# A change to a kernel

A Trainium2 kernel in Tile. Each change is traced through the code before it is run; then its result is given, and at the end why.

## The inputs

From the reference program:

~~~python
D_MODEL = 1024
BATCH = 1
SEQ = 1024
DEPTH = 2
CHUNK = 64
N_MIXERS = 2
N_RWKV = (DEPTH + 1) // 2
N_SSM = DEPTH // 2
RWKV_HEAD = 64
RWKV_HEADS = D_MODEL // RWKV_HEAD
DECAY_LORA = 64
AAA_LORA = 64
GATE_LORA = 160
GN_EPS = 64e-5
SSM_GROUP = 16
SSM_GROUPS = D_MODEL // SSM_GROUP
SSM_STATE = 64
D_FF = 4 * D_MODEL
DN_ALPHA = (2.0 * DEPTH) ** 0.25
DN_BETA = (8.0 * DEPTH) ** -0.25
LN_EPS = 1e-5
kernel_name = "rwkv7_s5_interleaved_deepnorm_trunk"
~~~

The reference program's inputs, by name, type and shape:

~~~text
x: float32 [1, 1024, 1024]
ln_g: float32 [4, 1024]
ln_b: float32 [4, 1024]
rw_mu: float32 [1, 6, 1024]
rw_w0: float32 [1, 1024]
rw_w1: float32 [1, 1024, 64]
rw_w2: float32 [1, 64, 1024]
rw_a0: float32 [1, 1024]
rw_a1: float32 [1, 1024, 64]
rw_a2: float32 [1, 64, 1024]
rw_g1: float32 [1, 1024, 160]
rw_g2: float32 [1, 160, 1024]
rw_k_k: float32 [1, 1024]
rw_k_a: float32 [1, 1024]
rw_r_k: float32 [1, 16, 64]
rw_wr: float32 [1, 1024, 1024]
rw_wk: float32 [1, 1024, 1024]
rw_wv: float32 [1, 1024, 1024]
rw_wo: float32 [1, 1024, 1024]
rw_lnx_g: float32 [1, 1024]
rw_lnx_b: float32 [1, 1024]
s5_a_re: float32 [1, 64, 64]
s5_a_im: float32 [1, 64, 64]
s5_log_dt: float32 [1, 64]
s5_b_re: float32 [1, 64, 64, 16]
s5_b_im: float32 [1, 64, 64, 16]
s5_c_re: float32 [1, 64, 16, 64]
s5_c_im: float32 [1, 64, 16, 64]
s5_d: float32 [1, 1024]
s5_w_glu: float32 [1, 1024, 2048]
mlp_w1: float32 [2, 1024, 4096]
mlp_w2: float32 [2, 4096, 1024]
~~~

## The kernel

This version passes the check below. Parts that the changes do not touch are left out, as marked.

~~~python
import math
from contextlib import ExitStack, contextmanager
import concourse.bass as bass
import concourse.tile as tile
from concourse import mybir
from concourse.masks import make_identity
F32 = mybir.dt.float32
F32R = mybir.dt.float32r
AF = mybir.ActivationFunctionType
ALU = mybir.AluOpType
AX = mybir.AxisListType
PSUM = bass.MemoryType.PSUM
DRAM = bass.MemoryType.DRAM
C = 1024
T = 1024
HT = 512
KT = 8
L = 64
KB2 = 2
INS1 = 12
INS2 = 13
VSH = (-1, 2, 2, 4, 64)
INS3 = 12
PACE = None
LN1R = -1
WO0R = 99000
S5R = 99500
LNG = (1, 3, 5)
LNT = (2, 5)
TB = 2
LN8R = 400000
MIXR = 100
W0B = 5
ARB = 5
GB = (2, 3, 4)
GV = True
AEN = (0, 0, 0, 0)
SEN = False
KBB = 2
KTB = 4
OB = 2
GTB = 1
LGB = 1
GWT = 'sq'
RK = (6000, 3000, 1000, 2500, 2000, 7000, 2600)
PB = 3
STB = 3
EB = (1, 1, 1, 1, (), 1)
GNG = (0, 0)
XM0 = False
G1L = True
WLG = (3, (), 0, 1)
STO = ()
STE = "scalar"
MIX0R = 1500
EVB = 4
LNU = (6,)
VM = ((0, 1, 3), (1, 3))
DECAY = math.exp(-0.5)
ALPHA = math.sqrt(2.0)
GN_EPS = 64e-5
LN_EPS = 1e-5
PV = ["mu0", "mu1", "mu2", "mu3", "mu4", "mu5", "w0", "a0", "k_k", "k_a", "r_k",
      "g0", "g1", "g2", "g3", "b0", "b1", "b2", "b3", "d"]
def trunk(ctx, tc, A):
    nc = tc.nc
    V, S, G, PE, SP = nc.vector, nc.scalar, nc.gpsimd, nc.tensor, nc.sync
    cp = ctx.enter_context(tc.tile_pool(name="cp", bufs=1))
    dr = ctx.enter_context(tc.tile_pool(name="dr", bufs=1, space=DRAM))
    wp = ctx.enter_context(tc.tile_pool(name="wp", bufs=3))
    ap = ctx.enter_context(tc.tile_pool(name="ap", bufs=1))
    tp = ctx.enter_context(tc.tile_pool(name="tp", bufs=2))
    pd = ctx.enter_context(tc.tile_pool(name="pd", bufs=3, space=PSUM))
    pl = ctx.enter_context(tc.tile_pool(name="pl", bufs=1, space=PSUM))
    pa = ctx.enter_context(tc.tile_pool(name="pa", bufs=2, space=PSUM))
    pc = ctx.enter_context(tc.tile_pool(name="pc", bufs=2, space=PSUM))
    @contextmanager
    def rank(base):
        keep = tc.cur_priority
        tc.cur_priority = base
        yield
        tc.cur_priority = keep
    kctx = ctx.enter_context(ExitStack())
    kp = kctx.enter_context(tc.tile_pool(name="kp", bufs=1))
    ident = cp.tile([128, 128], F32, name="ident")
    make_identity(nc, ident)
    pv = cp.tile([128, len(PV), KT], F32, name="pv")
    SP.dma_start(pv, A["pv"])
    pvh = kp.tile([128, 2, KT], F32, name="pvh")
    V.tensor_scalar(pvh, pv[:, 6:8], 0.5, None, op0=ALU.mult)
    kam = kp.tile([128, KT], F32, name="kam")
    V.tensor_scalar(kam, pv[:, PV.index("k_a")], -1.0, 1.0, op0=ALU.mult, op1=ALU.add)
    half = cp.tile([128, 1], F32, name="half")
    V.memset(half, 0.5)
    mum = kp.tile([128, 6, KT], F32, name="mum")
    V.tensor_scalar(mum, pv[:, 0:6], -1.0, 1.0, op0=ALU.mult, op1=ALU.add)
    def vec(n, k):
        i = PV.index(n)
        return pv[:, i, k : k + 1]
    ones_c = cp.tile([128, 128], F32, name="ones_c")
    V.memset(ones_c, 1.0 / C)
    hsel = kp.tile([128, 2], F32, name="hsel")
# ... lines 103 to 105 left out
    rksel = kp.tile([128, KT, 2], F32, name="rksel")
# ... lines 107 to 110 left out
    cmask = kp.tile([128, 8, L], F32, name="cmask")
    V.memset(cmask, 1.0)
    V.memset(cmask[:, :, 0:1], 0.0)
    sel = cp.tile([128, 2, 64], F32, name="sel")
    V.tensor_copy(sel, ident.rearrange("p (n e) -> p e n", e=2))
    mhalf = cp.tile([128, 64], F32, name="mhalf")
    V.memset(mhalf, -0.5)
    esum = kp.tile([128, 8], F32, name="esum")
    V.tensor_reduce(esum, ident.rearrange("p (b u) -> p b u", u=16), axis=AX.X, op=ALU.add)
    emask = kp.tile([128, 2], F32, name="emask")
    V.tensor_reduce(emask, esum.rearrange("p (b e) -> p e b", e=2), axis=AX.X, op=ALU.add)
    amask = kp.tile([128, 1, 2, L], F32, name="amask")
    V.memset(amask, 1.0)
    for p0 in (0, 64):
        for j, base in ((0, -1), (1, 0)):
# ... lines 126 to 129 left out
            )
    def split(src, hi, lo, e=None):
        S.copy(hi, src)
        (e or V).tensor_sub(lo, src, hi.bitcast(F32))
    def turn(out, x, idt, upper):
        if upper:
            PE.matmul(out, x, idt, start=True, stop=True)
        else:
            PE.transpose(out, x, idt)
    nw = [0]
    low = {}
    def wload(src, kt, n, key=None):
        step = 512 // n
        out = []
        for k0 in range(0, kt, step):
            kept = low.get((key, k0)) if key else None
            raw = wp.tile([128, step, n], F32, tag="wraw", name="wraw", bufs=2)
            SP.dma_start(raw, src[:, k0 : k0 + step])
            hi = wp.tile([128, step, n], F32R, tag="whi", name="whi")
            lo = wp.tile([128, step, n], F32R, tag="wlo", name="wlo")
            nw[0] += 1
            if kept is not None:
                SP.dma_start(lo.bitcast(F32).rearrange("p k n -> p (k n)"), kept)
                S.copy(hi, raw)
            else:
                split(raw, hi, lo, G if nw[0] % WLG[0] in WLG[1] and WLG[2] <= nw[0] < WLG[3] else V)
                if key:
                    low[key, k0] = dr.tile([128, 512], F32, name=f"low{len(low)}")
                    SP.dma_start(low[key, k0], lo.bitcast(F32).rearrange("p k n -> p (k n)"))
            out += [(hi[:, k], lo[:, k]) for k in range(step)]
        return out
    def inorder(prods):
        for x, y in zip(prods, prods[1:]):
            tc.add_manual_dep(y.ins, x.ins.name, mybir.DependencyInfo(
                mybir.DependencyClass.NoSync, mybir.DependencyReason.DATA), reason="order")
    bulk, hops = [], []
    ST = getattr(nc, STE)
    def mmb(p, w, x, **kw):
        bulk.append((PE.matmul(p, w, x, **kw).ins, x.shape[-1]))
    def mm3(p, whi, wlo, xh, xl, first, last):
        mmb(p, whi, xh, start=first, stop=False)
        mmb(p, whi, xl, start=False, stop=False)
        mmb(p, wlo, xh, start=False, stop=last)
    def pace(first, pauses, step):
        at, lim = 0, []
        for m, names in enumerate(hops):
            at += first if m == 0 else pauses[m - 1]
            for nm in names:
                lim.append((at, nm))
                at += step[m]
        done, j = 0, -1
        for ins, n in bulk:
            while j + 1 < len(lim) and lim[j + 1][0] <= done:
                j += 1
            if j >= 0 and done < at:
                tc.add_manual_dep(ins, lim[j][1], mybir.DependencyInfo(
                    mybir.DependencyClass.NoSync, mybir.DependencyReason.DATA), reason="pace")
            done += n
    def dense(p, w, xs):
        n = len(xs)
        for k in range(n):
            mm3(p, w[k][0], w[k][1], xs[k][0], xs[k][1], k == 0, k == n - 1)
    def optile(H, hl):
        if H == 1:
            return sp.tile([128, HT], F32R, tag="oB" + hl, name="oB" + hl, bufs=8)
        return ap.tile([128, HT], F32R, tag="oA" + hl, name="oA" + hl, bufs=8)
    def operand(src, H=0, e=None):
        h, l = optile(H, "h"), optile(H, "l")
        split(src, h, l, e)
        return h, l
    def psd():
        return pd.tile([128, HT], F32, tag="d", name="d")
    names = ["r", "k", "sg", "a", "g", "y"]
    scr = {n: dr.tile([C, T], F32, name="s_" + n) for n in names}
    scr["v"] = dr.tile([T, C], F32, name="s_v")
    carry_p = kp.tile([128, 3], F32, name="carry_p")
    pick = kp.tile([128, 2, 128], F32, name="pick")
# ... lines 207 to 209 left out
    def rwkv_proj(H):
        t0 = H * HT
        xs = []
        def wraw(nm, k0):
            w = wp.tile([128, 4, 128], F32, tag="wraw", name="wsc", bufs=2)
            SP.dma_start(w, A[nm][:, k0 : k0 + 4])
            return w
        first = []
        for k in range(KT):
            t = ap.tile([128, HT + 1], F32, tag="xs", name="xs", bufs=8)
            if H == 0:
                V.memset(t[:, 0:1], 0.0)
                SP.dma_start(t[:, 1:], A["xT"][k * 128 : (k + 1) * 128, 0:HT])
                if k == 0:
                    first = [wraw("wa1", k0) for k0 in (0, 4)]
            else:
                SP.dma_start(t, A["xT"][k * 128 : (k + 1) * 128, t0 - 1 : t0 + HT])
            xs.append(t)
        def spare(tag, n, bufs, pool=kp):
            t = pool.tile([128, n, HT], F32R, tag=tag, name="oS", bufs=bufs)
            return [t[:, k] for k in range(n)]
        def spare0():
            t = spare("vsa", 2, 2) + spare("vsa", 2, 2)
            for _ in range(4):
                t += spare("kbt", 1, KTB)
            t += [stash[:, k, l] for k in (1, 2, 3) for l in range(2)]
            t += spare("o", 1, OB) + spare("o", 1, OB)
            return [(t[2 * k], t[2 * k + 1]) for k in range(KT)]
        def mixes(j, dst=None):
            for k in range(KT):
                m = tp.tile([128, HT], F32, tag="m", name="m")
# ... lines 241 to 243 left out
                else:
                    m2 = tp.tile([128, HT], F32, tag="ev", name="m2", bufs=EVB)
# ... lines 246 to 264 left out
        def scaled(nm, parts):
            p = psd()
            n = 128 // len(parts)
            for k0 in range(0, KT, 4):
# ... lines 269 to 272 left out
                hi = wp.tile([128, 4, 128], F32R, tag="whi", name="whi")
                lo = wp.tile([128, 4, 128], F32R, tag="wlo", name="wlo")
# ... lines 275 to 278 left out
        def shifted(nm, ci, js):
            p1 = scaled(nm, [mum[:, j] for j in js])
            p2 = scaled(nm, [pv[:, j] for j in js])
            e = tp.tile([128, HT], F32, tag="ev", name="e2", bufs=EVB)
            S.copy(e, p2)
            hd = tp.tile([128, HT], F32, tag="ev", name="hd", bufs=EVB)
# ... lines 285 to 291 left out
        def half_sigmoid(t):
            S.activation(t, t, AF.Identity, bias=half, scale=0.5)
        hd = shifted("wa1", 0, (1, 4))
        S.activation(hd[0:64], hd[0:64], AF.Tanh)
        if H == 0:
            stash = ap.tile([128, 2 * KB2, 2, HT], F32R, tag="q", name="stash", bufs=1)
# ... lines 298 to 302 left out
        def gate_c():
            p = scaled("g1c", [mum[:, 5], pv[:, 5]])
            e = tp.tile([128, HT], F32, tag="ev", name="e2", bufs=EVB)
# ... lines 306 to 313 left out
            hd = tp.tile([128, HT], F32, tag="ev", name="hd", bufs=EVB)
# ... lines 315 to 319 left out
        def gate_a():
            hd = shifted("g1a", 1, (5,))
            S.activation(hd, hd, AF.Tanh, scale=0.5)
            half_sigmoid(hd)
            split(hd, *gx)
        for f in ((gate_a, gate_c) if G1L else (gate_c, gate_a)):
            f()
        def store_out(out, n, e):
            (ST if out in STO else SP).dma_start(scr[out][n * 128 : (n + 1) * 128, t0 : t0 + HT], e)
        w2, wg = [None], [None, None]
        def rates(n):
# ... lines 331 to 337 left out
            for j, out in ((0, "sg"), (1, "a")):
                e = tp.tile([128, HT], F32, tag="ev", name="ev", bufs=EVB)
# ... lines 340 to 342 left out
        def gate(n):
            if n % 4 == 0:
                wg[0] = wload(A["g2a"][:, n // 4], 4, 128, f"g2a{n}")
                rawb = wp.tile([128, 512], F32, tag="wraw", name="w2raw", bufs=2)
                SP.dma_start(rawb, A["g2b"][:, n * 128 : n * 128 + 512])
                wg[1] = wp.tile([128, 512], F32R, tag="whi", name="w2st")
# ... lines 349 to 354 left out
            e = tp.tile([128, HT], F32, tag="ev", name="ev", bufs=EVB)
            S.copy(e, p)
            store_out("g", n, e)
        def square(wn, out, xm, n):
            p = psd()
            w = [x for k0 in (0, 4) for x in wload(A[wn][n][:, k0 : k0 + 4], 4, 128, f"{wn}{n}-{k0}")]
            dense(p, w, xm)
            e = tp.tile([128, HT], F32, tag="ev", name="ev", bufs=EVB)
            S.copy(e, p)
            store_out(out, n, e)
        def squares(wn, out, xm, n):
            pp = [psd(), psd()]
            for k0 in (0, 4):
                ws = [wload(A[wn][n + j][:, k0 : k0 + 4], 4, 128, f"{wn}{n + j}-{k0}") for j in range(2)]
                for k in range(4):
                    for j in range(2):
                        mm3(pp[j], *ws[j][k], *xm[k0 + k], k0 + k == 0, k0 + k == KT - 1)
            for j in range(2):
                e = tp.tile([128, HT], F32, tag="ev", name="ev", bufs=EVB)
                S.copy(e, pp[j])
                store_out(out, n + j, e)
# ... lines 376 to 407 left out
        for cb in range(4):
# ... lines 409 to 421 left out
            for h in range(2):
                e = tp.tile([128, 2, 256], F32, tag="ev", name="evv", bufs=EVB)
# ... lines 424 to 430 left out
    NC, NP = 4, 4
# ... lines 432 to 436 left out
    def elem(m):
        D = Unit()
        D.m, D.H, D.q, D.t0 = m, m // 4, m % 2, (m // 2) * 256
        D.KB, D.AR, D.o, D.vsa = [], [], {}, {}
        D.bo = kp.tile([128, NC, NP], F32, tag="bo", name="bo", bufs=3)
        D.PL = kp.tile([128, NC, NP], F32, tag="PL", name="PL", bufs=3)
        for j in range(2):
            n0 = 4 * D.q + 2 * j
            ld = {}
            for nm in ("k", "sg", "a", "r"):
                t = kp.tile([128, 512], F32, tag="ld" + nm, name="ld" + nm, bufs=EB[3] if nm in EB[4] else 1)
# ... lines 448 to 451 left out
            def v3(t):
                return t.rearrange("p (c l) -> p c l", l=L)
            def per(i):
                return slice(256 * i, 256 * i + 256)
            def ci(t):
                return t[:, :, 2 * j : 2 * j + 2].rearrange("p c i -> p i c")
            sq = kp.tile([128, HT], F32, tag="sq", name="sq", bufs=EB[0])
            kk = kp.tile([128, HT], F32, tag="kk", name="kk", bufs=EB[1])
# ... lines 460 to 462 left out
            ps = pa.tile([128, HT], F32, tag="a", name="pss")
            for tt in range(4):
                PE.matmul(ps[:, tt * 2 : tt * 2 + 2], sq[:, tt * 128 : (tt + 1) * 128], hsel, start=True, stop=True)
            rn = kp.tile([128, 8], F32, tag="rn", name="rn", bufs=2)
# ... lines 467 to 470 left out
            pn = pa.tile([128, HT], F32, tag="a", name="pn")
# ... lines 472 to 475 left out
            E = kp.tile([128, 8, L + 1], F32, tag="E", name="E", bufs=EB[5])
# ... lines 477 to 480 left out
            kf = kp.tile([128, HT], F32, tag="kf", name="kf", bufs=EB[2])
# ... lines 482 to 485 left out
            ar = kp.tile([128, 8, 2, L], F32, tag="AR", name="AR", bufs=ARB)
            kb = kp.tile([128, 8, 2, L], F32, tag="KB", name="KB", bufs=KBB)
# ... lines 488 to 495 left out
            pb = pa.tile([128, HT], F32, tag="a", name="pb")
# ... lines 497 to 505 left out
    def amat(D):
        shp = [128, 2, NC, NP, 2, L]
        if D.m in (1, 3, 5):
            at = ap.tile(shp, F32, tag="q", name="AT2", bufs=1)
        else:
            at = kp.tile(shp, F32, tag="AT", name="AT", bufs=1)
        D.at = at
        for j in range(2):
            for c2 in range(2):
                pp = [pa.tile([128, 2, 2, 128], F32, tag="a", name="pA") for h in range(2)]
# ... lines 516 to 527 left out
    def kbtrans(D):
        D.kbt = {}
        for j in range(2):
            for c2 in range(2):
                p = pc.tile([128, 2, 2, 128], F32, tag="c", name="pT")
                for cc in range(2):
                    for i in range(2):
                        PE.transpose(p[:, cc, i], D.KB[j][:, 4 * i + 2 * c2 + cc].rearrange("p j l -> p (j l)"), ident)
                t = kp.tile([128, 2, 2, 128], F32, tag="kbt", name="kbt", bufs=KTB)
                S.copy(t, p)
                D.kbt[j, c2] = t
    def invert(D):
        at = D.at
        xa = kp.tile([128, 32, 32], F32, tag="xa", name="xa", bufs=1)
        x1 = kp.tile([128, 2, 16, 32], F32, tag="x1", name="x1", bufs=1)
        tmp = x1[:, 0].rearrange("p u j -> p (u j)")
        blk = x1[:, 1]
        xh = pl.tile([128, HT], F32, tag="l", name="xh")
        xv = xh.rearrange("p (t j) -> p t j", t=32)
        xt = kp.tile([128, 16, L], F32, tag="XT", name="XT", bufs=2)
# ... lines 548 to 568 left out
        pv1 = pl2 = pl.tile([128, HT], F32, tag="l", name="pv1").rearrange("p (u j) -> p u j", u=16)
# ... lines 570 to 591 left out
    def pct(name):
        return pc.tile([128, HT], F32, tag="c", name=name)[:, 0:256].rearrange("p (i v) -> p i v", i=NP)
    def chain(D, half):
        q, AR, at, xt = D.q, D.AR, D.at, D.xt
        if half == 0:
            hops.append([])
        vsa = kp.tile([128, 2, 2, NP, 64], F32, tag="vsa", name="vsa", bufs=2)
# ... lines 599 to 604 left out
        if st is None:
            st = kp.tile([128, NP, 64], F32, tag="st", name="st", bufs=STB)
            V.memset(st, 0.0)
        o = kp.tile([128, 2, NP, 64], F32, tag="o", name="o", bufs=OB)
        for cl in range(2):
            c = 2 * half + cl
            hop = []
            def arc(i, k):
                return AR[i // 2][:, 4 * (i % 2) + c, k]
# ... lines 614 to 618 left out
            R = o[:, cl]
# ... lines 620 to 629 left out
            stn = kp.tile([128, NP, 64], F32, tag="st", name="st", bufs=STB)
# ... lines 631 to 643 left out
    def gnorm(D, half):
        def gwt(shape, name):
            if D.m < 4:
                return tp.tile(shape, F32, tag="la", name=name, bufs=2)
            return kp.tile(shape, F32, tag=GWT, name=name, bufs=1)
# ... lines 649 to 652 left out
        sm = kp.tile([128, 8], F32, tag="sm", name="sm", bufs=2)
        V.tensor_reduce(sm, og, axis=AX.X, op=ALU.add)
# ... lines 655 to 658 left out
        vr = kp.tile([128, 8], F32, tag="sm", name="vr", bufs=2)
        V.tensor_reduce(vr, sq, axis=AX.X, op=ALU.add)
# ... lines 661 to 664 left out
        if half == 0:
            D.lg = kp.tile([128, 2, 256], F32, tag="lg", name="lg", bufs=LGB)
# ... lines 667 to 681 left out
        gt = kp.tile([128, NP, 128], F32, tag="gt", name="gt", bufs=GTB)
        SP.dma_start(gt, scr["g"][rows, t0 : t0 + 128].rearrange("(i p) t -> p i t", p=128))
        p = pc.tile([128, HT], F32, tag="c", name="py").rearrange("p (u h c l) -> p u h c l", u=2, h=2, c=2)
# ... lines 685 to 688 left out
        SP.dma_start(scr["y"][rows, t0 : t0 + 128].rearrange("(i p) t -> p i t", p=128), gt)
    def run(gen):
        for _ in gen:
            pass
# ... lines 693 to 704 left out
        last = None
# ... lines 706 to 744 left out
    def htile(H):
        if H == 0:
            return ap.tile([128, HT + 1], F32, tag="xs", name="hA", bufs=8)[:, 0:HT]
        return sp.tile([128, HT], F32, tag="hB", name="hB", bufs=8)
    def layer_norm(h, gi, H, split_out=True):
        g, b = f"g{gi}", f"b{gi}"
        def lt(name, tag="la"):
            return tp.tile([128, HT], F32, tag=tag, name=name, bufs=2)
        def plt(name):
            return pl.tile([128, HT], F32, tag="l", name=name)
        a, b2 = lt("sa"), lt("sb")
        G.tensor_add(a, h[0], h[1])
        G.tensor_add(a, a, h[2])
        V.tensor_add(b2, h[3], h[4])
        for t in h[5:7]:
            V.tensor_add(b2, b2, t)
        V.tensor_add(b2, b2, h[7])
        V.tensor_add(a, a, b2)
        pm = plt("pm")
        PE.matmul(pm, ones_c, a, start=True, stop=True)
        for t in h:
            V.tensor_sub(t, t, pm)
        sa = [lt("sq0"), lt("sq1")]
        for k, t in enumerate(h):
            if k < 2:
                S.activation(sa[k], t, AF.Square)
            else:
                q = lt("sq", "m")
                S.activation(q, t, AF.Square)
                (G if k % 2 else V).tensor_add(sa[k % 2], sa[k % 2], q)
        V.tensor_add(sa[0], sa[0], sa[1])
        pq = plt("pq")
        for t in range(4):
            PE.matmul(pq[:, t : t + 1], sa[0][:, t * 128 : (t + 1) * 128], ones_c[:, 0:1], start=True, stop=True)
        rs = tp.tile([128, 4], F32, tag="rs", name="rs")
        V.tensor_scalar(rs, pq[:, 0:4], LN_EPS, None, op0=ALU.add)
        G.tensor_tensor(rs, rs, mhalf[:, 0:4], op=ALU.pow)
        rb = lt("rb").rearrange("p (t n) -> p t n", t=4)
        S.copy(rb, rs.unsqueeze(2).broadcast_to([128, 4, 128]))
        pr = plt("pr")
        for t in range(4):
            PE.transpose(pr[:, t * 128 : (t + 1) * 128], rb[:, t], ident)
        ops = []
        for k, t in enumerate(h):
            V.tensor_mul(t, t, pr)
            S.activation(t, t, AF.Identity, bias=vec(b, k), scale=vec(g, k))
            if split_out:
                ops.append(operand(t, H, G if k in LNG else V))
        return ops
    def last_norm(h, gi, c):
        g, b = f"g{gi}", f"b{gi}"
        HW = HT // 2
        cs = slice(HW * c, HW * c + HW)
        hc = [t[:, cs] for t in h]
        ab = tp.tile([128, 2, HW], F32, tag="la", name="sab", bufs=2)
        a, b2 = ab[:, 0], ab[:, 1]
        G.tensor_add(a, hc[0], hc[1])
        G.tensor_add(a, a, hc[2])
        V.tensor_add(b2, hc[3], hc[4])
        V.tensor_add(b2, b2, hc[5])
        pm = pl.tile([128, HT], F32, tag="l", name="pm")[:, 0:HW]
        parts = [a, b2, hc[6], hc[7]]
        for k, x in enumerate(parts):
            PE.matmul(pm, ones_c, x, start=k == 0, stop=k == 3)
        sab = tp.tile([128, 2, HW], F32, tag="la", name="sq01", bufs=2)
        for k, t in enumerate(hc):
            V.tensor_sub(t, t, pm)
            if k < 2:
                S.activation(sab[:, k], t, AF.Square)
            else:
                q = tp.tile([128, HT], F32, tag="m", name="sq")[:, 0:HW]
                S.activation(q, t, AF.Square)
                (G if k in LNT else V).tensor_add(sab[:, int(k in LNT)], sab[:, int(k in LNT)], q)
        pq = pl.tile([128, HT], F32, tag="l", name="pq")
        for t in range(2):
            for j in range(2):
                PE.matmul(pq[:, t : t + 1], sab[:, j, t * 128 : (t + 1) * 128], ones_c[:, 0:1], start=j == 0, stop=j == 1)
        rs = tp.tile([128, 4], F32, tag="rs", name="rs")[:, 0:2]
        V.tensor_scalar(rs, pq[:, 0:2], LN_EPS, None, op0=ALU.add)
        G.tensor_tensor(rs, rs, mhalf[:, 0:2], op=ALU.pow)
        rb = tp.tile([128, 4, 128], F32, tag="la", name="rb", bufs=2)
        S.copy(rb[:, 0:2], rs.unsqueeze(2).broadcast_to([128, 2, 128]))
        pr = pl.tile([128, HT], F32, tag="l", name="pr")
        for j in range(2):
            PE.transpose(pr[:, j * 128 : (j + 1) * 128], rb[:, j], ident)
        for k, t in enumerate(hc):
            V.tensor_mul(t, t, pr[:, 0:HW])
            if k in LNU:
                G.tensor_scalar(t, t, vec(g, k), vec(b, k), op0=ALU.mult, op1=ALU.add)
            else:
                S.activation(t, t, AF.Identity, bias=vec(b, k), scale=vec(g, k))
            SP.dma_start(A["out"][k * 128 : (k + 1) * 128, HT + HW * c : HT + HW * c + HW], t)
    def yload(H):
        ys = []
        for k in range(KT):
            y = tp.tile([128, HT], F32, tag="m", name="yl")
            SP.dma_start(y, scr["y"][k * 128 : (k + 1) * 128, H * HT : (H + 1) * HT])
            ys.append(operand(y, H))
        return ys
    def wo(H):
        t0 = H * HT
        ys = yload(H)
        hs = []
        for n in range(KT):
            p = psd()
            dense(p, wload(A["wo"][n], KT, 128), ys)
            h = htile(H)
            SP.dma_start(h, A["xT"][n * 128 : (n + 1) * 128, t0 : t0 + HT])
            V.scalar_tensor_tensor(h, h, ALPHA, p, op0=ALU.mult, op1=ALU.add)
            hs.append(h)
        return hs
    def mlp(i, H, h, xo):
        nb = 32 // KB2
        nw = 512 // KB2
        qs = {}
        def up(b):
            qs[b] = []
            for n in range(KB2):
                p = psd()
                dense(p, wload(A["mw1"][i, b * KB2 + n], KT, 128), xo)
                r = tp.tile([128, HT], F32, tag="ev", name="rl", bufs=EVB)
                S.activation(r, p, AF.Relu)
                G.tensor_mul(r, r, r)
                qt = qbuf[:, n + KB2 * (b % 2)]
                split(r, qt[:, 0], qt[:, 1])
                qs[b].append((qt[:, 0], qt[:, 1]))
        def down(b, cs=slice(0, HT)):
            for n2 in range(C // nw):
                w = wload(A["mw2"][i, b, n2], KB2, nw)
                for n in range(nw // 128):
                    p = psd()[:, cs]
                    dense(p, [(x[:, n * 128 : (n + 1) * 128], y[:, n * 128 : (n + 1) * 128]) for x, y in w],
                          [(x[:, cs], y[:, cs]) for x, y in qs[b]])
                    z = h[n2 * (nw // 128) + n][:, cs]
                    if b == 0:
                        V.scalar_tensor_tensor(z, z, ALPHA, p, op0=ALU.mult, op1=ALU.add)
                    else:
                        V.tensor_add(z, z, p)
        up(0)
        last = TB if i == 1 and H == 1 else 0
        for b in range(nb - last):
            if b + 1 < nb:
                up(b + 1)
            down(b)
            yield
        if last:
            for b in range(nb - last + 1, nb):
                up(b)
            for c in range(2):
                for b in range(nb - last, nb):
                    down(b, slice(256 * c, 256 * c + 256))
                yield
    def glu(H, h):
        ys = yload(H)
        for n in range(KT):
            p1, p2 = psd(), psd()
            dense(p2, wload(A["glu"][KT + n], KT, 128), ys)
            s = tp.tile([128, HT], F32, tag="ev", name="sgl", bufs=EVB)
            S.activation(s, p2, AF.Tanh, scale=0.5)
            G.tensor_scalar(s, s, 0.5, 0.5, op0=ALU.mult, op1=ALU.add)
            dense(p1, wload(A["glu"][n], KT, 128), ys)
            V.tensor_mul(s, s, p1)
            V.scalar_tensor_tensor(h[n], h[n], ALPHA, s, op0=ALU.mult, op1=ALU.add)
    SL = 8
    NSC = HT // SL
    tT = dr.tile([KT, 128, 2, 4, 128], F32, name="tT")
    tB = dr.tile([KT, 128, 4, 2, 128], F32, name="tB")
    tC = dr.tile([KT, 128, 4, 2, 128], F32, name="tC")
    def s5_tables():
        n = [0]
        def t32():
            n[0] += 1
            return pp.tile([128, 32], F32, name=f"q{n[0]}")
        pw = pp.tile([128, 2, 32, 9], F32, name="pw")
        dt, lr, li, mg, th, sn, cs, tq, tr = (t32() for _ in range(9))
        SP.dma_start(dt, A["s5ldt"])
        SP.dma_start(lr, A["s5are"])
# ... lines 922 to 927 left out
        MG = 12582912.0
        V.tensor_scalar(tq, th, 1.0 / (2 * math.pi), MG, op0=ALU.mult, op1=ALU.add)
        V.tensor_scalar(tq, tq, -MG, None, op0=ALU.add)
        c1 = 6.28125
        c2 = 0.0019350051879882812
        c3 = 2 * math.pi - c1 - c2
        for cc in (c1, c2, c3):
            V.scalar_tensor_tensor(th, tq, -cc, th, op0=ALU.mult, op1=ALU.add)
        V.tensor_scalar(th, th, 0.5, None, op0=ALU.mult)
        V.tensor_scalar(th, th, math.pi / 2, -math.pi / 2, op0=ALU.min, op1=ALU.max)
        S.activation(sn, th, AF.Sin)
        V.tensor_scalar(cs, th, -1.0, math.pi / 2, op0=ALU.mult, op1=ALU.add)
        V.tensor_scalar(cs, cs, math.pi, None, op0=ALU.min)
        S.activation(cs, cs, AF.Sin)
        V.tensor_mul(tq, sn, cs)
        V.tensor_mul(tr, sn, sn)
        V.tensor_scalar(tq, tq, 2.0, None, op0=ALU.mult)
        V.tensor_scalar(tr, tr, -2.0, 1.0, op0=ALU.mult, op1=ALU.add)
        V.memset(pw[:, 0, :, 0], 1.0)
        V.memset(pw[:, 1, :, 0], 0.0)
        V.tensor_mul(pw[:, 0, :, 1], mg, tr)
        V.tensor_mul(pw[:, 1, :, 1], mg, tq)
        for j in (1, 2, 4):
            sp_ = [128, 2, 32, j]
            w1, w2 = (pp.tile([128, 2, 32, 4], F32, tag=nm, name=nm, bufs=1)[:, :, :, 0:j] for nm in ("wx", "wy"))
# ... lines 953 to 957 left out
        for l in range(4):
# ... lines 959 to 962 left out
            else:
# ... lines 964 to 967 left out
                V.tensor_mul(im, re1, im1)
                V.tensor_scalar(im, im, 2.0, None, op0=ALU.mult)
            V.tensor_copy(aw[:, l, :, 1], re)
            V.tensor_scalar(bw[:, l, :, 0], im, -1.0, None, op0=ALU.mult)
        den, nr, cr, ci = mg, dt, cs, tr
        V.tensor_mul(den, lr, lr)
        V.tensor_mul(tq, li, li)
        V.tensor_add(den, den, tq)
        V.reciprocal(den, den)
        V.tensor_scalar(nr, pw[:, 0, :, 1], -1.0, None, op0=ALU.add)
        ni = pw[:, 1, :, 1]
        V.tensor_mul(cr, nr, lr)
# ... lines 980 to 986 left out
        kpads = [pp.tile([128, 4, 16, 16], F32, name=f"kpad{j}") for j in range(2)]
        for kpad in kpads:
            G.memset(kpad[:, :, 0:8], 0.0)
        bc = pp.tile([128, 2, 2, 32, 16], F32, name="bc")
# ... lines 991 to 993 left out
        bb, b2, c2 = (pp.tile([128, 2, 32, 16], F32, name=nm) for nm in ("bb", "b2", "c2"))
# ... lines 995 to 1004 left out
        c1 = bc[:, 1]
        S.mul(c1[:, 1], c1[:, 1], -1.0)
        for f in range(KT):
            gs = slice(4 * f, 4 * f + 4)
            kpad = kpads[f % 2]
            ca = pp.tile([128, 4, 2, 9, 16], F32, tag="ca", name="ca", bufs=1)
            bp = pp.tile([128, 4, 2, 8, 16], F32, tag="bp", name="bp", bufs=1)
            def expand(dst, x, y, npow):
                S.copy(dst[:, :, :, 0], x[:, :, gs].rearrange("p r g c -> p g r c"))
                w = pp.tile([128, 4, 2, 8, 16], F32, tag="tw", name="tw", bufs=1)[:, :, :, 0 : npow - 1]
                sh4 = [128, 4, npow - 1, 16]
                pr_, pi_ = (pw[:, k, gs, 1:npow].unsqueeze(3).broadcast_to(sh4) for k in range(2))
                for ri in range(2):
                    V.tensor_mul(dst[:, :, ri, 1:], pr_, x[:, ri, gs].unsqueeze(2).broadcast_to(sh4))
                    V.tensor_mul(w[:, :, ri], pi_, y[:, ri, gs].unsqueeze(2).broadcast_to(sh4))
                V.tensor_add(dst[:, :, :, 1:], dst[:, :, :, 1:], w)
# ... lines 1021 to 1023 left out
            p = pa.tile([128, 4, 128], F32, tag="a", name="pk")
# ... lines 1025 to 1038 left out
            bs = pp.tile([128, 4, 2, 128], F32, tag="bs", name="bs", bufs=1)
            for hf in range(2):
                p = pa.tile([128, 2, 2, 128], F32, tag="a", name="pb2")
# ... lines 1042 to 1047 left out
    def s5(H, h):
        hb = s5p.tile([128, 32, 2, NSC + 1], F32, tag="hb", name="hb", bufs=1)
# ... lines 1050 to 1054 left out
        for f2 in range(4):
            u1 = s5p.tile([128, 2, 8, 4, 16], F32, tag="u1", name="u1", bufs=2)
            for j in range(2):
                p = pa.tile([128, 4, 128], F32, tag="a", name="pu1")
                src = h[2 * f2 + j].rearrange("p (m s) -> p s m", s=4)
                for s in range(4):
                    PE.transpose(p[:, s], src[:, 3 - s], ident)
                S.copy(u1[:, j].rearrange("p g s c -> p s g c"), p.rearrange("p s (g c) -> p s g c", g=8))
            for j in range(2):
                f = 2 * f2 + j
                p = pc.tile([128, HT], F32, tag="c", name="pu2").rearrange("p (g n) -> p g n", g=8)
                for g in range(8):
                    for e in range(2):
                        PE.matmul(p[64 * (1 - e) : 64 * (1 - e) + 64, g], u1[:, j, g].rearrange("p s c -> p (s c)"),
                                  sel[:, e], start=True, stop=True)
                u = s5p.tile([128, 8, NSC], F32, tag="ug", name="ug", bufs=8)
                S.copy(u, p)
                ug.append(u)
                tb = s5p.tile([128, 4, 2, 128], F32, tag="tab", name="tb", bufs=4)
                SP.dma_start(tb, tB[f])
                p = pa.tile([128, 4, 2, NSC], F32, tag="a", name="pbu")
                for g2 in range(4):
                    for ri in range(2):
                        for par in range(2):
                            qs = slice(64 * par, 64 * par + 64)
                            PE.matmul(p[qs, g2, ri], tb[:, g2, ri, qs], u[:, 2 * g2 + par], start=True, stop=True)
                S.copy(hb[:, 4 * f : 4 * f + 4, :, 1:], p)
        def advance(dst, src, l):
            n = len(range(*dst.indices(NSC + 1)))
            for e, g0, g1 in ((V, 0, 16), (G, 16, 32)) if n > 16 else ((V, 0, 32),):
                shp = [128, g1 - g0, 2, n]
                t1, t2 = (s5p.tile([128, 1024], F32, tag="u1", name=nm, bufs=2)[:, 0 : (g1 - g0) * 2 * n].rearrange(
                    "p (g r n) -> p g r n", g=g1 - g0, r=2) for nm in ("t1", "t2"))
                x = hb[:, g0:g1, :, src]
                e.tensor_mul(t1, x, aw[:, l, g0:g1].unsqueeze(3).broadcast_to(shp))
                for ri in range(2):
                    e.tensor_mul(t2[:, :, ri], x[:, :, 1 - ri],
                                 bw[:, l, g0:g1, ri : ri + 1].broadcast_to([128, g1 - g0, n]))
                e.tensor_add(t1, t1, t2)
                y = hb[:, g0:g1, :, dst]
                e.tensor_add(y, y, t1)
        for l in range(3):
            d = 1 << l
            advance(slice(2 * d, NSC + 1, 2 * d), slice(d, NSC, 2 * d), l)
        for c in range(8, NSC + 1, 8):
            advance(slice(c, c + 1), slice(c - 8, c - 7), 3)
        for l in (2, 1, 0):
            d = 1 << l
            advance(slice(d, NSC, 2 * d), slice(0, NSC - d, 2 * d), l)
        if H == 0:
            carry[0] = sp.tile([128, 32, 2], F32, tag="cy", name="cy", bufs=1)
            V.tensor_copy(carry[0], hb[:, :, :, NSC])
        for f2 in range(4):
            y1 = s5p.tile([128, SL, 4, 2, 16], F32, tag="u1", name="y1", bufs=2)
            tabs = []
            for f in (2 * f2, 2 * f2 + 1):
                tt = s5p.tile([128, 2, 512], F32, tag="tab", name="tt", bufs=4)
                SP.dma_start(tt, tT[f].rearrange("p two g n -> p two (g n)"))
                tcm = s5p.tile([128, 4, 2, 128], F32, tag="tab", name="tcm", bufs=4)
                SP.dma_start(tcm, tC[f])
                tabs.append((f, tt.rearrange("p two (g n) -> p two g n", g=4), tcm))
            pp = [r.tile([128, HT], F32, tag=t, name="py").rearrange("p (g n) -> p g n", g=4)
                  for r, t in ((pc, "c"), (pa, "a"))]
            for g2 in range(4):
                for par in range(2):
                    for j, (f, tv, tcm) in enumerate(tabs):
                        PE.matmul(pp[par][64 * j : 64 * j + 64, g2], ug[f][:, 2 * g2 + par], tv[:, par, g2],
                                  start=g2 == 0, stop=False, skip_group_check=True)
            prods = []
            for g2 in range(4):
                for ri in range(2):
                    for j, (f, tv, tcm) in enumerate(tabs):
                        for par in range(2):
                            qs = slice(64 * par, 64 * par + 64)
                            prods.append(PE.matmul(pp[par][64 * j : 64 * j + 64, g2], hb[qs, 4 * f + g2, ri, 0:NSC],
                                                   tcm[qs, g2, ri], start=False, stop=ri == 1, skip_group_check=True))
            inorder(prods)
            for par in range(2):
                S.copy(y1[:, :, :, par].rearrange("p t g c -> p g t c"), pp[par].rearrange("p g (t c) -> p g t c", t=SL))
            for j in range(2):
                f = 2 * f2 + j
                js = slice(64 * j, 64 * j + 64)
                p = pl.tile([128, HT], F32, tag="l", name="pyt").rearrange("p (t n) -> p t n", t=SL)
                for t in range(SL):
                    PE.transpose(p[:, t], y1[js, t].rearrange("p g r c -> p (g r c)"), ident[js, js])
                y = s5p.tile([128, HT], F32, tag="yg", name="yg", bufs=1)
                V.scalar_tensor_tensor(y.rearrange("p (c t) -> p t c", t=SL), h[f].rearrange("p (c t) -> p t c", t=SL),
                                       vec("d", f), p, op0=ALU.mult, op1=ALU.add)
                S.activation(y, y, AF.Gelu_apprx_tanh)
                SP.dma_start(scr["y"][f * 128 : (f + 1) * 128, H * HT : (H + 1) * HT], y)
    def store(H, h):
        for k in range(KT):
            SP.dma_start(A["out"][k * 128 : (k + 1) * 128, H * HT : (H + 1) * HT], h[k])
    core()
    kctx.close()
    sp = ctx.enter_context(tc.tile_pool(name="sp", bufs=1))
    aw = sp.tile([128, 4, 32, 2], F32, name="aw")
    bw = sp.tile([128, 4, 32, 2], F32, name="bw")
    qbuf = ap.tile([128, 2 * KB2, 2, HT], F32R, tag="q", name="qbuf", bufs=1)
    tc.cur_priority = 200000
    hA, xo = first_out
    ma = mlp(0, 0, hA, xo)
    for _ in range(INS1):
        next(ma)
    hB = wo(1)
    with rank(99000):
        xoB = layer_norm(hB, 0, 1)
    run(ma)
    with tc.tile_pool(name="pp", bufs=1) as pp:
        with rank(S5R):
            s5_tables()
    s5p = ctx.enter_context(tc.tile_pool(name="s5p", bufs=1))
    with rank(99000):
        layer_norm(hA, 1, 0, False)
    with rank(99300):
        s5(0, hA)
    mb = mlp(0, 1, hB, xoB)
    for _ in range(INS3):
        next(mb)
    glu(0, hA)
    with rank(99000):
        xo = layer_norm(hA, 2, 0)
    run(mb)
    with rank(99000):
        layer_norm(hB, 1, 1, False)
    with rank(99400):
        s5(1, hB)
    ma = mlp(1, 0, hA, xo)
    for _ in range(INS2):
        next(ma)
    glu(1, hB)
    with rank(99000):
        xoB = layer_norm(hB, 2, 1)
    run(ma)
    with rank(99000):
        layer_norm(hA, 3, 0, False)
    store(0, hA)
    mb = mlp(1, 1, hB, xoB)
    for _ in range(32 // KB2 - TB + 1):
        next(mb)
    with rank(LN8R):
        last_norm(hB, 3, 0)
    run(mb)
    with rank(99000):
        last_norm(hB, 3, 1)
    if PACE:
        pace(*PACE)
def layout(inp):
# ... lines 1203 to 1209 left out
    lnx = np.stack([g["rw_lnx_g"][0], g["rw_lnx_b"][0]])
    def blocks(w, n, kt=KT):
        return w.reshape(kt, 128, w.shape[1] // n, n).transpose(2, 1, 0, 3)
    for nm in ("wr", "wk"):
        out[nm] = blocks(g["rw_" + nm][0], 128)
    def gperm(w):
        return w.reshape(-1, 2, 2, 2, 2, 64)[:, :, :, :, ::-1].transpose(0, 1, 2, 4, 3, 5).reshape(-1, C)
    out["wo"] = blocks(gperm(g["rw_wo"][0].T).T, 128)
    def hperm(w):
        return w.reshape(-1, 2, 4, 2, 64).transpose(0, 1, 3, 2, 4).reshape(-1, C)
    out["lnx"] = hperm(lnx)
    out["wv"] = blocks(hperm(g["rw_wv"][0]), 256)
    out["wa1"] = blocks(np.concatenate([g["rw_w1"][0], g["rw_a1"][0]], 1), 128)[0]
    w = g["rw_g1"][0]
    out["g1a"] = blocks(w[:, :128], 128)[0]
    out["g1c"] = blocks(np.concatenate([w[:, 128:]] * 4, 1), 128)[0]
    out["wa2"] = np.concatenate([g["rw_w2"][0], g["rw_a2"][0]], 0).reshape(128, 2, 4, 128)
    w = gperm(g["rw_g2"][0])
    out["g2a"] = w[:128].reshape(128, 2, 4, 128)
    out["g2b"] = np.concatenate([w[128:]] * 4, 0)
    out["mw1"] = np.stack([blocks(w, 128) for w in g["mlp_w1"]])
    nw = 512 // KB2
    out["mw2"] = g["mlp_w2"].reshape(2, 32 // KB2, KB2, 128, C // nw, nw).transpose(0, 1, 4, 3, 2, 5)
    out["glu"] = blocks(g["s5_w_glu"][0], 128)
    def states(a):
        return a.reshape((32, 2, 64) + a.shape[2:]).transpose((1, 2, 0) + tuple(range(3, a.ndim + 1))).reshape((128, 32) + a.shape[2:])
# ... lines 1236 to 1242 left out
def kernel(**inputs):
# ... lines 1244 to 1246 left out
    arrays = {f"in_{n}_dram": a for n, a in layout(inputs).items()}
    nc = bacc.Bacc("TRN2", target_bir_lowering=False, num_devices=1)
    aps = {n[3:-5]: nc.dram_tensor(n, a.shape, mybir.dt.from_np(a.dtype), kind="ExternalInput").ap()
           for n, a in arrays.items()}
    aps["out"] = nc.dram_tensor("out_0_dram", (C, T), F32, kind="ExternalOutput").ap()
    with tile.TileContext(nc, schedule_with_timeline_sim=True) as tc, ExitStack() as ctx:
        trunk(ctx, tc, aps)
    r = run_bass_kernel_spmd(nc, [arrays], core_ids=[0])
    return np.ascontiguousarray(r.results[0]["out_0_dram"].T)[None]
~~~

## The check

Each version is built for the chip and then run in the instruction-level simulator with its race detector on. The run must end, and the outputs must be finite and agree with the reference within bounds. A version can fail by a data race, a semaphore race, a deadlock, NaN or inf, wrong values, a read of memory that it has not written, or a refusal by the build. The simulator fills memory that was never written with NaN and refuses most reads of bytes that still belong to an earlier tile. Tile gives a tile its slot at its first write; tiles of one tag take their slots in the order in which the code first writes them, while other ready work may be reordered; a deadlock over slots is found when the kernel is built. The race detector takes semaphore waits and drains, with what follows from them, as order. Queue order serves between TensorE's matmuls and transposes, except in the row-tile case below; on another engine it does not order a compute instruction's write after an earlier compute instruction's read, whatever the distance. It also counts as data races, when nothing orders them, two engines on one PSUM bank and 32-partition quadrant, reads included; two matmuls from different row tiles of one tiling mode into one bank and quadrant; and two Pool instructions in which different Q7 cores both read or both write the same 16 partitions, the cores being counted from each operand's start partition. A wait on an engine's compute instruction covers its earlier compute instructions. Most reads of SBUF or PSUM bytes last written under another tensor's name are refused, padding included.

## Change 1, to the kernel above

~~~diff
--- before.py
+++ after.py
@@ -28,6 +28,7 @@
 LNG = (1, 3, 5)
 LNT = (2, 5)
 TB = 2
+JB = 3
 LN8R = 400000
 MIXR = 100
 W0B = 5
@@ -853,8 +854,7 @@
             V.scalar_tensor_tensor(h, h, ALPHA, p, op0=ALU.mult, op1=ALU.add)
             hs.append(h)
         return hs
-    def mlp(i, H, h, xo):
-        nb = 32 // KB2
+    def blocks(i, h, xo, qbuf):
         nw = 512 // KB2
         qs = {}
         def up(b):
@@ -868,7 +868,7 @@
                 qt = qbuf[:, n + KB2 * (b % 2)]
                 split(r, qt[:, 0], qt[:, 1])
                 qs[b].append((qt[:, 0], qt[:, 1]))
-        def down(b, cs=slice(0, HT)):
+        def down(b, first=False, cs=slice(0, HT)):
             for n2 in range(C // nw):
                 w = wload(A["mw2"][i, b, n2], KB2, nw)
                 for n in range(nw // 128):
@@ -876,24 +876,98 @@
                     dense(p, [(x[:, n * 128 : (n + 1) * 128], y[:, n * 128 : (n + 1) * 128]) for x, y in w],
                           [(x[:, cs], y[:, cs]) for x, y in qs[b]])
                     z = h[n2 * (nw // 128) + n][:, cs]
-                    if b == 0:
+                    if first:
                         V.scalar_tensor_tensor(z, z, ALPHA, p, op0=ALU.mult, op1=ALU.add)
                     else:
                         V.tensor_add(z, z, p)
+        return up, down
+    def mlp(i, h, xo, qbuf):
+        nb = 32 // KB2
+        up, down = blocks(i, h, xo, qbuf)
         up(0)
-        last = TB if i == 1 and H == 1 else 0
-        for b in range(nb - last):
+        for b in range(nb):
             if b + 1 < nb:
                 up(b + 1)
-            down(b)
+            down(b, b == 0)
             yield
-        if last:
-            for b in range(nb - last + 1, nb):
-                up(b)
-            for c in range(2):
-                for b in range(nb - last, nb):
-                    down(b, slice(256 * c, 256 * c + 256))
-                yield
+    def both(i, hP, hQ, P, Q, tops, first, after):
+        nw = 512 // KB2
+        P1, P2, Q2 = P[0:4], P[4:8], Q[4:8]
+        T1, T2, T3, T4 = tops
+        qs = {}
+        def raw(pool, tag, f, k0):
+            t = pool.tile([128, 4, 128], F32, tag=tag, name="raw", bufs=2)
+            d = SP.dma_start(t, A["mw1"][i, f][:, k0 : k0 + 4])
+            if pool is tp:
+                tc.add_manual_dep(d.ins, after.ins.name, mybir.DependencyInfo(
+                    mybir.DependencyClass.Sync, mybir.DependencyReason.DATA), reason="order")
+            return t
+        def weights(t):
+            hi = wp.tile([128, 4, 128], F32R, tag="whi", name="whi")
+            lo = wp.tile([128, 4, 128], F32R, tag="wlo", name="wlo")
+            split(t, hi, lo)
+            return hi, lo
+        def product(p, t, xs, add=False):
+            hi, lo = weights(t)
+            for k in range(4):
+                for j, (w, x) in enumerate(((hi, xs[k][0]), (hi, xs[k][1]), (lo, xs[k][0]))):
+                    PE.matmul(p, w[:, k], x, start=not add and k + j == 0, stop=k == 3 and j == 2, skip_group_check=True)
+        def ev(name):
+            return tp.tile([128, HT], F32, tag="ev", name=name, bufs=EVB)
+        def power(dst, x):
+            S.activation(dst, x, AF.Relu)
+            G.tensor_mul(dst, dst, dst)
+            qh, ql = (jp.tile([128, HT], F32R, tag=nm, name=nm, bufs=6) for nm in ("qh", "ql"))
+            split(dst, qh, ql)
+            return qh, ql
+        def up(b):
+            f1, f2 = 2 * b, 2 * b + 1
+            r11, r12 = raw(wp, "wraw", f1, 0), raw(wp, "wraw", f1, 4)
+            r21, r22 = raw(tp, "m", f2, 0), raw(tp, "m", f2, 4)
+            s1, s2 = (tp.tile([128, 4, 128], F32, tag="la", name=nm, bufs=2) for nm in ("s1", "s2"))
+            G.tensor_add(s1, r21, r22)
+            G.tensor_sub(s2, s1, r11)
+            pa_ = psd()
+            product(pa_, r11, P1)
+            m1 = ev("m1")
+            S.copy(m1, pa_)
+            pb_ = psd()
+            product(pb_, s2, T2)
+            V.tensor_add(m1, pb_, m1)
+            product(pa_, r12, P2, True)
+            r = ev("rl")
+            c1 = power(r, pa_)
+            G.tensor_sub(r21, r11, r21)
+            pc_ = psd()
+            product(pc_, r21, T3)
+            u3 = ev("u3")
+            V.tensor_add(u3, pc_, m1)
+            pd_ = psd()
+            product(pd_, s1, T1)
+            m5 = ev("m5")
+            S.copy(m5, pd_)
+            G.tensor_sub(s2, r12, s2)
+            pe_ = psd()
+            product(pe_, r22, T4)
+            G.tensor_add(m5, m5, u3)
+            V.tensor_sub(u3, u3, pe_)
+            product(pd_, s2, Q2, True)
+            V.tensor_add(m1, pd_, m1)
+            c2, c4, c3 = power(u3, u3), power(m5, m5), power(m1, m1)
+            qs[b] = (c1, c2), (c3, c4)
+        def down(b):
+            for n2 in range(C // nw):
+                w = wload(A["mw2"][i, b, n2], KB2, nw)
+                for n in range(nw // 128):
+                    for h, q, fresh in ((hP, qs[b][0], b == first), (hQ, qs[b][1], False)):
+                        p = psd()
+                        dense(p, [(x[:, n * 128 : (n + 1) * 128], y[:, n * 128 : (n + 1) * 128]) for x, y in w], q)
+                        z = h[n2 * (nw // 128) + n]
+                        if fresh:
+                            V.scalar_tensor_tensor(z, z, ALPHA, p, op0=ALU.mult, op1=ALU.add)
+                        else:
+                            V.tensor_add(z, z, p)
+        return up, down
     def glu(H, h):
         ys = yload(H)
         for n in range(KT):
@@ -1150,10 +1224,13 @@
     sp = ctx.enter_context(tc.tile_pool(name="sp", bufs=1))
     aw = sp.tile([128, 4, 32, 2], F32, name="aw")
     bw = sp.tile([128, 4, 32, 2], F32, name="bw")
-    qbuf = ap.tile([128, 2 * KB2, 2, HT], F32R, tag="q", name="qbuf", bufs=1)
+    def qtile():
+        return ap.tile([128, 2 * KB2, 2, HT], F32R, tag="q", name="qbuf", bufs=1)
+    NB = 32 // KB2
     tc.cur_priority = 200000
+    qbuf = qtile()
     hA, xo = first_out
-    ma = mlp(0, 0, hA, xo)
+    ma = mlp(0, hA, xo, qbuf)
     for _ in range(INS1):
         next(ma)
     hB = wo(1)
@@ -1163,38 +1240,80 @@
     with tc.tile_pool(name="pp", bufs=1) as pp:
         with rank(S5R):
             s5_tables()
-    s5p = ctx.enter_context(tc.tile_pool(name="s5p", bufs=1))
+    sctx = ctx.enter_context(ExitStack())
+    s5p = sctx.enter_context(tc.tile_pool(name="s5p", bufs=1))
     with rank(99000):
         layer_norm(hA, 1, 0, False)
     with rank(99300):
         s5(0, hA)
-    mb = mlp(0, 1, hB, xoB)
-    for _ in range(INS3):
-        next(mb)
-    glu(0, hA)
-    with rank(99000):
-        xo = layer_norm(hA, 2, 0)
-    run(mb)
+    run(mlp(0, hB, xoB, qbuf))
     with rank(99000):
         layer_norm(hB, 1, 1, False)
     with rank(99400):
         s5(1, hB)
-    ma = mlp(1, 0, hA, xo)
-    for _ in range(INS2):
-        next(ma)
+    sctx.close()
+    jp = ctx.enter_context(tc.tile_pool(name="jp", bufs=1))
+    glu(0, hA)
+    with rank(99000):
+        xo = layer_norm(hA, 2, 0)
+    t3 = []
+    for k in range(4):
+        t = jp.tile([128, HT], F32, tag="qh", name="t3", bufs=6)
+        G.tensor_sub(t, hA[k + 4], hA[k])
+        t3.append(t)
     glu(1, hB)
     with rank(99000):
         xoB = layer_norm(hB, 2, 1)
-    run(ma)
+    ua, da = blocks(1, hA, xo, qbuf)
+    ua(0)
+    for b in range(JB - 1):
+        ua(b + 1)
+        da(b, b == 0)
+    tops = [[], [], [], []]
+    t3b = qtile()
+    with rank(99100):
+        for k in range(4):
+            a = tp.tile([128, HT], F32, tag="m", name="ta")
+            V.tensor_sub(a, xo[k][0].bitcast(F32), hB[k])
+            V.tensor_add(a, a, xo[k][1].bitcast(F32))
+            d = [jp.tile([128, HT], F32R, tag="t1", name="t1", bufs=8) for _ in range(2)]
+            split(a, *d)
+            tops[0].append(d)
+            a = tp.tile([128, HT], F32, tag="m", name="tb")
+            G.tensor_add(a, t3[k], hB[k])
+            d = [jp.tile([128, HT], F32R, tag="t2", name="t2", bufs=8) for _ in range(2)]
+            split(a, *d)
+            tops[1].append(d)
+            after = G.tensor_sub(a, a, hB[k + 4])
+            tops[3].append(operand(a))
+        for k in range(4):
+            d = t3b[:, k, 0], t3b[:, k, 1]
+            split(t3[k], *d)
+            tops[2].append(d)
+    uj, dj = both(1, hB, hA, xoB, xo, tops, JB, after)
+    uj(JB)
+    da(JB - 1, JB == 1)
+    for b in range(JB + 1, NB):
+        uj(b)
+        dj(b - 1)
+    qbuf = qtile()
+    ub, db = blocks(1, hB, xoB, qbuf)
+    ub(0)
+    dj(NB - 1)
     with rank(99000):
         layer_norm(hA, 3, 0, False)
     store(0, hA)
-    mb = mlp(1, 1, hB, xoB)
-    for _ in range(32 // KB2 - TB + 1):
-        next(mb)
-    with rank(LN8R):
-        last_norm(hB, 3, 0)
-    run(mb)
+    for b in range(JB - TB):
+        ub(b + 1)
+        db(b)
+    for b in range(JB - TB + 1, JB):
+        ub(b)
+    for c in range(2):
+        for b in range(JB - TB, JB):
+            db(b, False, slice(256 * c, 256 * c + 256))
+        if c == 0:
+            with rank(LN8R):
+                last_norm(hB, 3, 0)
     with rank(99000):
         last_norm(hB, 3, 1)
     if PACE:
~~~

### Trace

1. Hunks, in order.
- `JB = 3`: new constant.
- `mlp` splits into `blocks` (`up`, `down`) and a loop; `qbuf` becomes an argument; `down` takes `first`.
- New `both`: seven half-K products for two weight blocks and both token halves; tags `wraw`(2), `m`(2), `la`(2), `whi`/`wlo`(3), `ev`(4), PSUM `d`(3), `qh`/`ql`(6); a Sync edge onto `after`.
- `qtile()`: several tiles on tag `q`, one slot.
- Main sequence: `s5p` is closed, `jp` opened; `t3` on tag `qh`; `t1`, `t2` (8 each); `T4` on `oA`; `T3` in `t3b`; tail reordered.

2. Algebra. With W11=r11, W12=r12, W21=r21, W22=r22: T1=Q1−P1 (`xo` hi+lo − hB[k]), `t3`=Q2−Q1, T2=`t3`+P1=Q2−T1, T4=T2−P2. s1=W21+W22, s2=s1−W11. m1=W11P1+s2·T2, c1=W11P1+W12P2. u3=m1+(W11−W21)T3; c2=u3−W22·T4; c4=u3+s1·T1; c3=s1·T1+(W12−s2)Q2+m1. Expanding c2 for W22: T2−T4=P2; for W21: T2−T3=P1; W11: P1−T2+T3=0. c3: W11 gets P1−T2+Q2=Q1, W12 gets Q2, s1 gets T2+T1−Q2=0. c4: W21 gets T2−T3+T1=Q1, W22 gets T2+T1=Q2. The identities hold. `t3` is read from hA before `da(0, True)` alters it, and hB is unscaled until `dj(3)` (`b == first`), which follows the `tops` in program order.

3. PSUM tag `d`, three slots, one `up`. Tiles pa_, pb_, pc_, pd_, pe_. pa_ is freed after the Relu, pb_ after `V.tensor_add(m1, pb_, m1)`, so pd_ and pe_ find slots; pd_ and pe_ live together, two of three. The resumed products use `start=False` on a bank no other live tile shares, so the bits stay set. Each VectorE op has one PSUM input. This closes.

4. Tag `ev`, four slots. m1, rl, u3, m5. All four can be live, and rl is freed after its `split`; `power` allocates no further `ev` tile. The next `up` waits only on the splits of c2, c4, c3, which need `qh` slots (step 5).

5. Tags `qh`/`ql`, six slots, four tiles per `up`. Do the next block's tiles wait on a `dj` that is written later? Order: `uj(3)`, `da(2)`, `uj(4)`, `dj(3)`, `uj(5)`.
- `t3` takes four `qh` slots. They are freed once `split(t3[k], *d)` into `t3b` is done.
- `uj(3)` writes c1, c2, c4, c3: four slots.
- `uj(4)` writes c1, c2 into the fifth and sixth slots. Its c4 and c3 need slots held by block 3, released only after `dj(3)` has read them.
- `dj(3)` reads all four of block 3's tiles in every n2 trip (nw=256, four n2, two n each), so none is released before n2=3. It needs `wraw`, `whi`, `wlo` and `d` tiles, written in code after those of `uj(4)`. `uj(4)`'s `d` tiles: pd_ is released after `V.tensor_add(m1, pd_, m1)`, pe_ after the `tensor_sub`; neither needs `qh`. Its `whi` tiles are released by the products, r12 by `G.tensor_sub(s2, r12, s2)`. So `dj(3)` proceeds while m5 and m1 stay in `ev`, which `dj` does not use. The splits of c4, c3 come earlier in code on ScalarE and VectorE, but ready work of other tags may be reordered past them. The cycle does not close here.
- `uj(5)` needs `ev` for m1: u3 and rl of block 4 are free; its c1 follows c4, c3 of block 4 on `qh`: after `dj(3)`, 4 held plus 2 free. The same pattern repeats to b=15.

6. Tag `q`, one slot: `qbuf`, then `t3b`, then a new `qbuf`. When is the first `qbuf` released? Its last reader is `da(JB - 1, JB == 1)` = `da(2)`, which reads `qs[2]`, views of `qbuf[:, 0:2]`. `t3b` is first written by `split(t3[k], *d)` and gets its slot only after `da(2)` finishes.
- `da(2)` stands in code after `uj(JB)`. It calls `wload` (`wraw`, `whi`, `wlo`) and `psd()`.
- `uj(3)` contains `pc_ = psd()` and `product(pc_, r21, T3)`, with T3=`tops[2]` in `t3b`.
- Tiles of one tag are first written in code order. On `d`: pa_, pb_, pc_, pd_, pe_ of `uj(3)`, then the eight `p` of `da(2)`. The first write of pc_ is `PE.matmul(p, w[:, 0], xs[0][0], start=True)` with `xs[0][0]` = `t3b[:, 0, 0]`.
- Chain: pc_'s first write needs `t3b` written; `t3b` needs the `q` slot; the slot needs `da(2)`'s matmuls complete; those are first writes of `d` tiles that come after pc_ in tag order. This is a cycle.
- Slot counts give the same result without the order on `d`. The `whi` tiles of `uj(3)` in order: r11, s2, r12, r21, s1, r22, s2, then `da(2)`'s four. The r21 tile is held until the T3 product. The s1 and r22 tiles can pass through the other two slots, but the last product into pd_ and `da(2)` still sit behind pc_ on `d`. On `qh`, `t3` also keeps four slots until `t3b` is written, so c4 and c3 of `uj(3)` block as well.
No printed line breaks the cycle: `t3b = qtile()` uses the same pool `ap`, tag `q`, `bufs=1`. The finding is a slot deadlock, independent of schedule.

7. The tail has the analogous point: new `qbuf` is written in `ub(0)`, needing `t3b` released. Its last reader is the T3 product of `uj(15)`, earlier in code, so this one closes. `ub(1)`, `db(0)`, `ub(2)` overwrite slices 0:2 only after `db(0)` in program order; `db(1)`, `db(2)` use slices 2:4 and 0:2.

8. Tag `oA`, eight slots each: `xo` holds all eight; `operand(a)` (H=0) adds four for T4. `xo[0:4]` are last read by `ua(2)` and by `ta`; Q2=`xo[4:8]` stay. The T4 tile for k=0 needs `xo[0]` released, whose `ta` read is in the same trip, earlier. Four freed, four needed; tag `m` alternates ta, tb in two slots and each is released after its split. This closes, as does the edge to `after`, which precedes `raw` in code.

9. Space. `jp` per partition: `qh` 6×2 KiB, `ql` 12 KiB, `t1` 16 KiB, `t2` 16 KiB = 56 KiB. The closed `s5p`: `hb` 32×2×65×4=16640 B, `u1` 2×4 KiB, `ug` 8×2 KiB, `tab` 4×4 KiB, `yg` 2 KiB, 59648 B against 57344 B. `jp` fits in what `s5p` gave back. Operands: GpSimd touches SBUF only; `wp.tile(tag="wraw", bufs=2)` matches the 2 KiB size.

10. Weighing. The arithmetic, space and most tags close. The cycle of step 6 (pc_ → `t3b` → slot `q` → `da(2)` → tag order on `d` behind pc_) is certain given that tiles of one tag are first written in code order, and a slot deadlock is found at build, before any simulation. The forecast is a deadlock; a build refusal for another cause is the less likely alternative.

Verdict before the run: it deadlocks (chance of passing: 12 in 100).

### Result

The version deadlocked.

~~~text
DeadlockException: Deadlock detected!
Tile qbuf_19888 (needed by I-19961, InstTensorCopy from kernel.py::133) is waiting for a slot of tag 'q' of pool 'ap' (bufs=1); all of that tag's slots are held by qbuf_9515.
Tile wraw_20179 (needed by I-20180, InstDMACopy from kernel.py::148) is waiting for a slot of tag 'wraw' (without tag= or offset=, a tile's tag is its name) of pool 'wp' (bufs=2); all of that tag's slots are held by wraw_20135, wraw_20157.
Tile whi_20100 (needed by I-20102, InstTensorCopy from kernel.py::133) is waiting for a slot of tag 'whi' (without tag= or offset=, a tile's tag is its name) of pool 'wp' (bufs=3); all of that tag's slots are held by whi_20043, whi_20062, whi_20082.
Tile raw_20545 (needed by I-20546, InstDMACopy from kernel.py::900) is waiting for a slot of tag 'm' of pool 'tp' (bufs=2); all of that tag's slots are held by raw_20227, raw_20229.
If the tiles on a line above must be live at the same time, raise bufs= for their tag or give some of them another tag.
  line 1371, in kernel: with tile.TileContext(nc, schedule_with_timeline_sim=True) as tc, ExitStack() as ctx:
~~~

## Trying a fix

Step 6 found this: `qbuf_19888` is `t3b`, its waiting I-19961 a copy in `split`, and `qbuf_9515` the first `qbuf`, on tag `q` with `bufs=1`. Placing `da(JB - 1, JB == 1)` ahead of `t3b = qtile()` lets that slot go before any `uj` tile.

~~~diff
--- before.py
+++ after.py
@@ -1270,4 +1270,5 @@
         ua(b + 1)
         da(b, b == 0)
+    da(JB - 1, JB == 1)
     tops = [[], [], [], []]
     t3b = qtile()
@@ -1293,5 +1294,4 @@
     uj, dj = both(1, hB, hA, xoB, xo, tops, JB, after)
     uj(JB)
-    da(JB - 1, JB == 1)
     for b in range(JB + 1, NB):
         uj(b)
~~~

`da(2)` now claims its `wraw`, `whi` and `d` tiles before `uj(3)`, reads the first `qbuf` out and frees `q`; `t3b` then frees four `qh` slots. It changes only `hA`, which `tops` do not read. No count or space total grows. The remaining risk is a fault the deadlock hid: the six `qh` slots between `uj(4)` and `dj(3)`, or rounding in the regrouped products. Both look sound on recounting. Chance of passing: 80 in 100.

The patched version passed the check.

The run confirms that the cycle is gone and that steps 2 to 5 and 7 to 9 hid no fault that this check finds; it was not made on a chip. The patch cures the fault for the check. It gives up the lead of `uj(3)` over `da(2)`. Placing `da(2)` ahead of `tops`, and not only of `uj(JB)`, is more than the tag order asks.

## Why change 1 failed

The check's rule decides: tiles of one tag are first written in code order, so on a `bufs=1` tag the old tile's last reader may not need a tile that stands, on its own tag, behind one whose first write waits for the new tile. Here that tag is `d`, where the tiles of `da(2)` stand behind `pc_`; `whi` fills because the products of `s1` and `r22` wait behind `pc_` too. Before the change one `qbuf` served all MLP blocks, so no second `q` tile had to wait in this stretch.

On a chip. The build stops while the instructions are being ordered, so no program exists and nothing reaches a chip.

The trace in hindsight. Step 6 decided it, and the first message line confirms it.

False in step 6: "The s1 and r22 tiles can pass through the other two slots". Their products write `pd_` and `pe_`, first written after `pc_`, so they cannot finish; the message shows all three `whi` slots held.

False in step 6: "Slot counts give the same result without the order on `d`". Without that order r21 and the last s2 would keep two of the three `whi` slots, and `pd_` and `pe_` two of the three on `d`, so `da(2)` could run; the argument itself used that order.

Apart from the place of `da(2)`, the patched version keeps the lines of steps 2 to 5 and 7 to 9, which settles those doubts for this check.

To carry over. When a change adds a tile to a tag whose slots are all taken, find the last use of the tile whose slot it needs. Check that no tile which that use needs stands, on its own tag, behind one whose first write waits for the new tile, or finds all its slots held by tiles that wait for the new one.
